# A change to a kernel

A Trainium2 kernel in Tile. Each change is traced through the code before it is run; then its result is given, and at the end why.

## The inputs

From the reference program:

~~~python
D_MODEL = 1024
BATCH = 1
SEQ = 1024
DEPTH = 1
DEC_BATCH = 1
DEC_SEQ = 64
PAST_LEN = 512
CHUNK = 64
LEFT_CHUNKS = 8
BAND = 512
N_HEADS_SB = 8
N_HEADS_CB = 8
HEAD_DIM = 64
WIDTH_SB = 512
WIDTH_CB = 512
REL_CLIP = 128
Q_BLOCK = 128
EPS = 1e-6
NEG_INF = -1e30
ATTN_SCALE = 0.125
IN_COLS = 6144
SPLIT_POINTS = (512, 1024, 1536, 2048, 2560, 3072, 3584, 4096, 5120)
kernel_name = "hybrid_stickbreak_chunkband_stream_step"
_drawn_inputs = setup_inputs
def setup_inputs(seed: int = 0) -> dict:
    key = jax.random.key(seed)
    ks = jax.random.split(key, 14)
    f = jnp.float32
    r = min(BAND, PAST_LEN)
    def nrm(k, shape, scale):
        return jax.random.normal(k, shape, f) * scale
    return {
        "x_prompt": nrm(ks[0], (BATCH, SEQ, D_MODEL), 1.0),
        "x_sample": nrm(ks[1], (DEC_BATCH, DEC_SEQ, D_MODEL), 1.0),
        "cache_sb_k": nrm(ks[2], (DEPTH, DEC_BATCH, PAST_LEN, N_HEADS_SB, HEAD_DIM), 1.0),
        "cache_sb_v": nrm(ks[3], (DEPTH, DEC_BATCH, PAST_LEN, N_HEADS_SB, HEAD_DIM), 1.0),
        "cache_cb_k": nrm(ks[4], (DEPTH, DEC_BATCH, r, N_HEADS_CB, HEAD_DIM), 1.0),
        "cache_cb_v": nrm(ks[5], (DEPTH, DEC_BATCH, r, N_HEADS_CB, HEAD_DIM), 1.0),
        "norm_w": 1.0 + nrm(ks[6], (DEPTH, D_MODEL), 0.05),
        "w_in": nrm(ks[7], (DEPTH, D_MODEL, IN_COLS), D_MODEL ** -0.5),
        "q_norm_w": 1.0 + nrm(ks[8], (DEPTH, HEAD_DIM), 0.05),
        "k_norm_w": 1.0 + nrm(ks[9], (DEPTH, HEAD_DIM), 0.05),
        "rel_bias": nrm(ks[10], (DEPTH, N_HEADS_CB, 2 * REL_CLIP + 1), 0.5),
        "w_proj_sb": nrm(ks[11], (DEPTH, WIDTH_SB, D_MODEL), WIDTH_SB ** -0.5),
        "w_proj_cb": nrm(ks[12], (DEPTH, WIDTH_CB, D_MODEL), WIDTH_CB ** -0.5),
        "w_out": nrm(ks[13], (DEPTH, D_MODEL, D_MODEL), D_MODEL ** -0.5),
    }
def setup_inputs(seed=0):
    import zlib
    import numpy as np
    out = dict(_drawn_inputs(seed))
    spreads = {}
    factors = {'cache_sb_k': 4.589, 'cache_cb_k': 3.275, 'q_norm_w': 8.0, 'rel_bias': 4.11}
    for name, (base, spread) in spreads.items():
        noise = np.random.default_rng([zlib.crc32(name.encode()), seed]).standard_normal(out[name].shape)
        drawn = base * np.exp(spread * noise) if base else spread * noise
        out[name] = jnp.asarray(drawn.astype(out[name].dtype))
    for name, factor in factors.items():
        out[name] = (out[name] * factor).astype(out[name].dtype)
    return out
~~~

## The kernel

This version passes the check below. Parts that the changes do not touch are left out, as marked.

~~~python
from contextlib import ExitStack
import concourse.bass as bass
import concourse.tile as tile
from concourse import mybir
from concourse._compat import with_exitstack
from concourse.masks import make_identity
F32 = mybir.dt.float32
F32R = mybir.dt.float32r
AF = mybir.ActivationFunctionType
OP = mybir.AluOpType
AX = mybir.AxisListType
PS = bass.MemoryType.PSUM
DR = bass.MemoryType.DRAM
D = 1024
KT = 8
NP = 1024
NS = 64
T = NP + NS
NT = 9
PAST = 512
NPAIR = 4
EPS = 1e-6
BIG = 1e30
CH = [(0, 384), (384, 768), (768, 1088)]
HF = T // 2
XC = [(0, 256), (256, HF)]
@with_exitstack
def hybrid_step_kernel(ctx: ExitStack, tc: tile.TileContext, x_prompt, x_sample, c_sbk, c_sbv, c_cbk, c_cbv,
                       norm_w, w_in, q_norm_w, k_norm_w, rel_bias, w_proj_sb, w_proj_cb, w_out,
                       y_p, y_s, o_sbk_p, o_sbv_p, o_cbk_p, o_cbv_p, o_sbk_s, o_sbv_s, o_cbk_s, o_cbv_s):
    nc = tc.nc
    V, A, G, TE, SP = nc.vector, nc.scalar, nc.gpsimd, nc.tensor, nc.sync
# ... lines 33 to 37 left out
    o_sbk_p, o_sbv_p, o_cbk_p, o_cbv_p, o_sbk_s, o_sbv_s, o_cbk_s, o_cbv_s = (
        a[0, 0].rearrange("t h d -> t (h d)")
        for a in (o_sbk_p, o_sbv_p, o_cbk_p, o_cbv_p, o_sbk_s, o_sbv_s, o_cbk_s, o_cbv_s))
    y_p, y_s = y_p[0], y_s[0]
    def rdma(out, in_):
        out, in_ = (a if isinstance(a, bass.AP) else a[:] for a in (out, in_))
        SP.dma_start(out.bitcast(F32), in_.bitcast(F32))
    def rows(t):
        return 128 if t < 8 else NS
    def tok(prompt, sample, t):
        return prompt[t * 128:(t + 1) * 128] if t < 8 else sample[:, :]
    def xc(t):
        return t * 128 if t < 4 else HF + (t - 4) * 128
    def pieces(a, b):
        out = []
        for c0, c1, n0 in ((0, 512, 0), (512, HF, NP), (HF, HF + 512, 512), (HF + 512, T, NP + 32)):
            x, y = max(a, c0), min(b, c1)
            if x < y:
                out.append((x - a, n0 + x - c0, y - x))
        return out
    dram = ctx.enter_context(tc.tile_pool(name="dram", bufs=1, space=DR))
    d_sbv = dram.tile([T, 512], F32, name="d_sbv")
    d_dv = dram.tile([T + PAST, 512], F32, name="d_dv")
    d_cbv = dram.tile([T, 512], F32, name="d_cbv")
    d_qT = {b: [dram.tile([128, 2, T], F32R, name=f"d_q{b}T{p}") for p in range(NPAIR)] for b in ("sb", "cb")}
    d_kT = {b: [dram.tile([128, 2, T], F32R, name=f"d_k{b}T{p}") for p in range(NPAIR)] for b in ("sb", "cb")}
    d_cT = {b: [dram.tile([128, 2, PAST], F32R, name=f"d_c{b}T{p}") for p in range(NPAIR)] for b in ("sb", "cb")}
    d_z = {b: [dram.tile([128, T], F32, name=f"d_z{b}{p}") for p in range(NPAIR)] for b in ("sb", "cb")}
    d_g = {b: [dram.tile([128, T], F32, name=f"d_g{b}{u}") for u in range(KT)] for b in ("sb", "cb")}
    d_o = {b: [[dram.tile([128, w], F32, name=f"d_o{b}{p}{h}") for h, w in enumerate((768, T - 768))]
               for p in range(NPAIR)] for b in ("sb", "cb")}
    d_rb = [dram.tile([128, 768], F32, name=f"d_rb{h}") for h in range(8)]
    consts = ctx.enter_context(tc.tile_pool(name="consts", bufs=1))
    def pad(pool, n):
        pool.tile([128, n // 4], F32, name=f"pad{n}", bufs=1)
    pad(consts, 96)
    ident = consts.tile([128, 128], F32, name="ident")
    make_identity(nc, ident)
    pad(consts, 64)
    wpool = ctx.enter_context(tc.tile_pool(name="wp", bufs=2))
    class Weights:
        def __init__(self):
            self.src, self.raw, self.sp = {}, {}, {}
        def load(self, key, pool, src, shape, extra="", nx=1):
            raw = pool.tile(shape, F32, name="wraw" + extra, bufs=nx if extra else 2)
            SP.dma_start(raw, src)
            self.raw[key] = (raw, pool, shape, extra)
        def hi(self, key):
            raw, pool, shape, extra = self.raw[key]
            h = pool.tile(shape, F32R, name="whi" + extra, bufs=2)
            A.activation(h, raw, AF.Copy)
            self.sp[key] = (h, None)
        def lo(self, key, eng=None):
            raw, pool, shape, extra = self.raw.pop(key)
            h = self.sp[key][0]
            l = pool.tile(shape, F32R, name="wlo" + extra, bufs=2)
            (eng or G).tensor_tensor(out=l, in0=raw, in1=h[:].bitcast(F32), op=OP.subtract)
            self.sp[key] = (h, l)
        def split(self, key, eng=None):
            self.hi(key)
            self.lo(key, eng)
    W = Weights()
    def load_unit(j):
        c = units[j][1]
        W.load(("u", j), wpool, w_in[:, c:c + 128].rearrange("(k p) n -> p k n", p=128), [128, KT, 128])
    xpool = ctx.enter_context(tc.tile_pool(name="xn", bufs=1, side="right"))
    x0 = xpool.tile([128, 4, T], F32R, name="xa")
    xm = xpool.tile([128, 2, 4, T], F32R, name="xm")
    x3 = xpool.tile([128, 4, T], F32R, name="xb")
    xhl = [[x0[:], xm[:, 0]], [xm[:, 1], x3[:]]]
    def xk(s, k):
        return xhl[s][k // 4][:, k % 4]
# ... lines 110 to 115 left out
    pairs += [("copy", 5120 + 128 * j, d_g["cb"][j:j + 2]) for j in range(0, 4, 2)]
    units = [("ev_act", 5120 + 128 * j, (AF.Copy, d_g["cb"][j])) for j in range(4, KT)]
    def put_t(dst, src):
        A.activation(dst[0], src, AF.Copy)
        V.tensor_tensor(out=dst[1], in0=src, in1=dst[0].bitcast(F32), op=OP.subtract)
    def make_t(tm, pool):
        x = lambda s, h, k, c: xhl[s][h][:, k, c * HF:(c + 1) * HF].bitcast(F32)
        def put(n, k, src):
            put_t([tm[n][s][:, k] for s in range(2)], src)
        def sub(a, b, k):
            d = pool.tile([128, HF], F32, name="d")
            V.tensor_tensor(out=d, in0=x(0, *a[:1], k, a[1]), in1=x(0, *b[:1], k, b[1]), op=OP.subtract)
            V.tensor_tensor(out=d, in0=d, in1=x(1, *a[:1], k, a[1]), op=OP.add)
            V.tensor_tensor(out=d, in0=d, in1=x(1, *b[:1], k, b[1]), op=OP.subtract)
            return d
        def less(h, c, d, k):
            e = pool.tile([128, HF], F32, name="d")
            V.tensor_tensor(out=e, in0=x(0, h, k, c), in1=d, op=OP.subtract)
            V.tensor_tensor(out=e, in0=e, in1=x(1, h, k, c), op=OP.add)
            return e
        def sums_of(k):
            d = sub((0, 1), (0, 0), k)
            yield 0, k, d
            d = less(1, 1, d, k)
            yield 1, k, d
            yield 3, k, less(1, 0, d, k)
            yield 2, k, sub((1, 1), (0, 1), k)
# ... lines 143 to 150 left out
    psF = ctx.enter_context(tc.tile_pool(name="af", bufs=2, space=PS))
    with ExitStack() as ph:
        sx = ExitStack()
        natx = sx.enter_context(tc.tile_pool(name="natx", bufs=2))
        pn = ph.enter_context(tc.tile_pool(name="pn", bufs=2, side="right"))
        p1x = ExitStack()
        p1 = p1x.enter_context(tc.tile_pool(name="p1", bufs=2))
        psA = ph.enter_context(tc.tile_pool(name="p1acc", bufs=1, space=PS))
        psT = ph.enter_context(tc.tile_pool(name="p1tr", bufs=2, space=PS))
        psK = ph.enter_context(tc.tile_pool(name="p1k", bufs=1, space=PS))
        TO = [8] + list(range(8))
        NB = [1024, 2560, 2816, 2048, 2304, 1280, 3072, 3328]
        nb = len(NB)
        xts, xns, hl, cks = {}, {}, {}, {}
        def load_x(t):
            xt = p1.tile([128, D], F32, name="xt", bufs=4)
            SP.dma_start(xt[:rows(t)], tok(x_prompt, x_sample, t))
            xts[t] = xt
        def load_nat(i, h):
            W.load((i, h), wpool if h == 0 else natx,
                   w_in[h * 512:(h + 1) * 512, NB[i]:NB[i] + 256].rearrange("(k p) n -> p k n", p=128),
                   [128, 4, 256], "" if h == 0 else "x")
        load_x(8)
        nw8 = pn.tile([8, 128], F32, name="nw8", bufs=1)
# ... lines 175 to 180 left out
        half = pn.tile([128, 8], F32, name="half", bufs=1)
        G.memset(half, -0.5)
        wqk = pn.tile([128, 2, 64], F32, name="wqk", bufs=1)
        rbs = {}
        def load_rb():
            rbs[0] = p1.tile([128, 8, 257], F32, name="ck", bufs=1)
            SP.dma_start(rbs[0], rel_bias[0:1].to_broadcast([128, 8, 257]))
        def make_rb(h):
            rb = rbs[0]
            rx = p1.tile([128, 768], F32, name="rx", bufs=3)
            V.tensor_scalar(rx[:, 0:512], rb[:, h, 256:257].to_broadcast([128, 512]), -1.0, None, op0=OP.mult)
            V.tensor_scalar(rx[:, 512:768], rb[:, h, 255::-1], -1.0, None, op0=OP.mult)
            SP.dma_start(d_rb[h], rx)
        def rsqrt(dst, src, scale, n):
            G.tensor_scalar(dst, src, scale, EPS, op0=OP.mult, op1=OP.add)
            G.tensor_tensor(out=dst, in0=dst, in1=half[:src.shape[0], :n], op=OP.pow)
        rst = {}
        def prep_s(t):
            r = rows(t)
            sq = p1.tile([128, D], F32, name="sq", bufs=1)
            ms = p1.tile([128, 1], F32, name="ms", bufs=4)
            rst[t] = p1.tile([128, 1], F32, name="rs", bufs=4)
            A.activation(sq[:r], xts[t][:r], AF.Square, accum_out=ms[:r])
            rsqrt(rst[t][:r], ms[:r], 1.0 / D, 1)
        def prep_a(t):
            r = rows(t)
            xt = xts.pop(t)
            xn = p1.tile([128, D], F32, name="xn", bufs=2)
            for c in (slice(0, 512), slice(512, D)):
                V.scalar_tensor_tensor(xn[:r, c], xt[:r, c], rst[t][:r], nw[:r, c], op0=OP.mult, op1=OP.mult)
            xns[t] = xn
        xs = pn.tile([128, KT, 128], F32R, name="xs", bufs=1)
        def prep_b(t):
            r = rows(t)
            xn = xns.pop(t)
            for hf in range(2):
                pt = psT.tile([128, 4, 128], F32, name="pt")
                for k in range(4):
                    TE.transpose(pt[:, k, :r], xn[:r, (hf * 4 + k) * 128:(hf * 4 + k + 1) * 128], ident[:r, :r])
                if t == 8:
                    s = xs[:, hf * 4:hf * 4 + 4]
                    A.activation(s[:, :, 0:64], pt[:, :, :r], AF.Copy)
                    V.tensor_tensor(out=s[:, :, 64:128], in0=pt[:, :, :r], in1=s[:, :, 0:64].bitcast(F32),
                                    op=OP.subtract)
                    continue
                h, l = (xhl[s][hf][:, :, xc(t):xc(t) + r] for s in range(2))
                A.activation(h, pt[:, :, :r], AF.Copy)
                V.tensor_tensor(out=l, in0=pt[:, :, :r], in1=h.bitcast(F32), op=OP.subtract)
        def fold(pool, ps):
            n = ps.shape[-1]
            lo = pool.tile([64, 256], F32, name="fl", bufs=1)
            A.activation(lo[:, :n], ps[64:128], AF.Copy)
            V.tensor_tensor(out=lo[:, :n], in0=ps[0:64], in1=lo[:, :n], op=OP.add)
            return lo
        def evac_nat(i, t, ps):
            r = rows(t)
            if t == 8:
                ps = fold(pn, ps)
            c0 = NB[i]
            grp = c0 // 512
            n0 = c0 % 512
            if grp in (2, 6):
                v = pn.tile([128, 256], F32, name="vst", bufs=3)
                A.activation(v[:r], ps[:r, :], AF.Copy)
# ... lines 245 to 253 left out
            sq = p1.tile([128, 256], F32, name="sqn")
            ms = p1.tile([128, 4], F32, name="msn")
            rs = p1.tile([128, 4], F32, name="rsn", bufs=3)
            qn = p1.tile([128, 4, 64], F32, name="qn", bufs=5)
            A.activation(qn[:r].rearrange("p h d -> p (h d)"), ps[:r, :], AF.Copy)
            A.activation(sq[:r], ps[:r, :], AF.Square)
            V.tensor_reduce(ms[:r], sq[:r].rearrange("p (h d) -> p h d", d=64), axis=AX.X, op=OP.add)
            rsqrt(rs[:r], ms[:r], 1.0 / 64, 4)
            return qn, rs
        def norm_nat(i, t, qn, rs):
            r = rows(t)
            n0 = NB[i] % 512
            isk = 1 if NB[i] // 512 == 5 else 0
            V.tensor_tensor(out=qn[:r], in0=qn[:r], in1=rs[:r, :, None].to_broadcast([r, 4, 64]), op=OP.mult)
            V.tensor_tensor(out=qn[:r], in0=qn[:r], in1=wqk[:r, None, isk, :].to_broadcast([r, 4, 64]),
                            op=OP.mult)
            if isk:
                if t == 8:
# ... lines 272 to 275 left out
        def post_nat(i, t, qn):
# ... lines 277 to 280 left out
            if t in (8, 4):
                hl[0] = p1.tile([128, 2, 2, 576], F32R, name="hl", bufs=3)
            h = hl[0]
            pt = psK.tile([128, 2, 128], F32, name="pk")
# ... lines 285 to 287 left out
            c = 512 if t == 8 else (t % 4) * 128
            o = slice(c, c + r)
            A.activation(h[:, :, 0, o], pt[:, :, :r], AF.Copy)
            V.tensor_tensor(out=h[:, :, 1, o], in0=pt[:, :, :r], in1=h[:, :, 0, o].bitcast(F32), op=OP.subtract)
            dst = (d_kT if isk else d_qT)["cb"]
# ... lines 293 to 297 left out
        def cache_load(b):
            src = c_sbk if b == "sb" else c_cbk
            ck = p1.tile([128, 4, 512], F32, name="ck", bufs=1)
            SP.dma_start(ck, src.rearrange("(t p) c -> p t c", p=128))
            cks[b] = ck
        def cache_pair(b, p):
            pt = psK.tile([128, 4, 128], F32, name="pc")
            for t in range(4):
                TE.transpose(pt[:, t], cks[b][:, t, p * 128:(p + 1) * 128], ident)
            h = p1.tile([128, 2, 512], F32R, name="hc", bufs=1)
            A.activation(h[:, 0], pt[:].rearrange("p t c -> p (t c)"), AF.Copy)
            V.tensor_tensor(out=h[:, 1], in0=pt[:].rearrange("p t c -> p (t c)"), in1=h[:, 0].bitcast(F32),
                            op=OP.subtract)
            rdma(d_cT[b][p], h)
        raws, blk, sums = {}, {}, {}
        def load_raw(n):
            if n >= 2 * len(pairs):
                if n == 2 * len(pairs):
                    load_unit(0)
                return
            i, h = divmod(n, 2)
            c = pairs[i][1]
            own = n % 3 == 2
            raws[n] = (natx if own else wpool).tile([128, 4, 256], F32, name="wrawx" if own else "wraw",
                                                    bufs=1 if own else 2)
            SP.dma_start(raws[n], w_in[h * 512:(h + 1) * 512, c:c + 256].rearrange("(k p) n -> p k n", p=128))
        def presum(n):
# ... lines 325 to 329 left out
            def total(x, y, op):
                d = ws.tile([128, 4, 128], F32, name="ws")
                V.tensor_tensor(out=d, in0=x, in1=y, op=op)
                return d[:]
            if s == 1:
                sums[1] = total(r1[:, :, b], r2[:, :, b], OP.add)
                sums[2] = total(sums[1], r1[:, :, a], OP.subtract)
            elif s == 4:
# ... lines 338 to 341 left out
        def prep(n):
            i, s = divmod(n, 7)
            if i >= len(pairs):
                return
            a, b = slice(0, 128), slice(128, 256)
            r1, r2 = raws[2 * i], raws[2 * i + 1] if s else None
            if s == 0:
# ... lines 349 to 353 left out
            else:
                src = sums[{1: 2, 2: 1, 4: 3, 6: 4}[s]]
            shape = [128, 2, 4, 128]
            if s in (2, 3, 4):
                t = natx.tile(shape, F32R, name="wlox" if s == 3 else "whix", bufs=2)
            else:
                t = wpool.tile(shape, F32R, name="whi" if s in (0, 5) else "wlo", bufs=2)
            A.activation(t[:, 0], src, AF.Copy)
            G.tensor_tensor(out=t[:, 1], in0=src, in1=t[:, 0].bitcast(F32), op=OP.subtract)
            blk[n] = t
# ... lines 364 to 366 left out
        idle = psK.tile([128, 4, 128], F32, name="pc")
        def beat(n):
            for k in range(n):
                TE.matmul(idle[:, k % 4], ident, ident, start=True, stop=True)
        beat(4)
        nwt = pn.tile([128, 8], F32, name="nwt", bufs=1)
        spread = [psF.tile([128, 512], F32, name="acc") for c in range(2)]
# ... lines 374 to 376 left out
        nw = p1.tile([128, D], F32, name="nw", bufs=1)
        for c in range(2):
            for k in range(4):
                TE.transpose(spread[c][:, k * 128:(k + 1) * 128],
                             nwt[:, 4 * c + k:4 * c + k + 1].to_broadcast([128, 128]), ident)
            V.tensor_copy(nw[:, c * 512:(c + 1) * 512], spread[c])
        beat(5)
        prep_s(8)
        prep_a(8)
        prep_s(0)
        prep_b(8)
        beat(3)
        prep_a(0)
        W.hi((0, 0))
        W.hi((0, 1))
        W.lo((0, 0), V)
        W.lo((0, 1), V)
        load_x(4)
        pend, raw1 = [], None
        def ready(j):
            if 2 < j < 7:
                prep_a(j + 1)
            prep_b(j)
            if j == 0:
                prep_s(1)
            if j < 3:
                prep_a(j + 1)
            if j + 2 < 8:
                prep_s(j + 2)
            if j + 5 < 8:
                load_x(j + 5)
        def product(ps, t, ns, k, n, first, last):
            w = W.sp[i, k // 4][n // (ns - 1)][:, k % 4]
            x = xs[:, k] if t == 8 else xk(n % 2, k)[:, xc(t):xc(t) + rows(t)]
            TE.matmul(ps, x, w, start=first, stop=last)
        for i in range(nb):
            for ti, t in enumerate(TO):
                r = rows(t)
                last = (i, ti) >= (nb - 1, NT - 3)
                ps = (psA if ti % 3 == 2 and not last else psF).tile([128, 512], F32, name="acc")[:, :256]
                ns = 2 if t == 8 else 3
                steps = [(k, n) for k in range(KT) for n in range(ns)]
                if i == 0:
                    steps.sort(key=lambda e: (e[1], e[0]))
                    if ti == 0:
                        part8, steps = steps[12:], steps[:12]
# ... lines 423 to 429 left out
                if i == 0 and ti == 0:
                    ps8 = ps
                    continue
                if i == 0 and ti == 1:
                    evac_nat(0, 8, ps8)
                if len(pend) >= 3 or (pend and pend[0][0] < i and ti > 3):
                    post_nat(*pend.pop(0))
                got = evac_nat(i, t, ps)
                if raw1:
# ... lines 439 to 459 left out
                if i >= 5 and p1x is not None and not pend and not raw1 and ti >= 3:
                    p1x.close()
                    p1x = None
                    tp = sx.enter_context(tc.tile_pool(name="tp", bufs=1))
                    pad(tp, 64)
                    tms = [[tp.tile([128, 4, HF], F32R, name=f"t{n}{s}") for s in "hl"] for n in range(4)]
                    ws = sx.enter_context(tc.tile_pool(name="ws", bufs=3))
                    tq = ph.enter_context(tc.tile_pool(name="tq", bufs=3))
# ... lines 468 to 497 left out
    with ExitStack() as ph:
        up = ph.enter_context(tc.tile_pool(name="a2u", bufs=3, side="right"))
        psB = ph.enter_context(tc.tile_pool(name="a2p", bufs=1, space=PS))
        LEAD, HB = 5, 4
        later = []
        def soon(n, f):
            later.append([n, f])
        def step():
            for e in later[:]:
                e[0] -= 1
                if e[0] < 0:
                    later.remove(e)
                    e[1]()
        def stores(pair, half, c, src, dst):
            a, b = XC[c]
            for o, n0, n in pieces(half * HF + a, half * HF + b):
                pair(dst[..., n0:n0 + n], src[..., o:o + n])
        def emit(i, w, half, c, src, ps):
# ... lines 516 to 518 left out
            if kind in ("sig", "silu", "copy"):
                sg = up.tile([128, 2, 288], F32R, name="hl", bufs=HB)[:, 0].bitcast(F32)
# ... lines 521 to 525 left out
            h = up.tile([128, 2, 288], F32R, name="hl", bufs=HB)
# ... lines 527 to 534 left out
            if ps:
                kf = up.tile([128, 288], F32, name="kf", bufs=2)
                V.tensor_copy(kf[:, :n], src[:, :n])
            def out():
                pt = psF.tile([128, 512], F32, name="acc")
                ko = up.tile([128, 2, 128], F32, name="ko", bufs=4)
# ... lines 541 to 543 left out
                if c == 1:
                    TE.transpose(pt[:32, 256:384], kf[:, 256:288], ident)
                    kos = up.tile([32, 128], F32, name="kos", bufs=2)
# ... lines 547 to 553 left out
        def dv_load(r0, rows_, cur, prev, c):
            a, b = (up.tile([128, 256], F32, name=x, bufs=3) for x in ("dva", "dvb"))
            if len(prev) == 1 and prev[0] is None:
                G.memset(a[0:1], 0.0)
                SP.dma_start(a[1:rows_], cur[0:rows_ - 1, c])
            else:
                o = 0
                for q in prev:
                    SP.dma_start(a[o:o + q.shape[0]], q[:, c])
                    o += q.shape[0]
            SP.dma_start(b[:rows_], cur[:, c])
            dvs.append((r0, rows_, c, a, b))
        def dv_sub():
            r0, r, c, a, b = dvs.pop(0)
            G.tensor_tensor(out=a[:r], in0=a[:r], in1=b[:r], op=OP.subtract)
            soon(0, lambda: SP.dma_start(d_dv[r0:r0 + r, c], a[:r]))
# ... lines 570 to 576 left out
        def dv_step(load):
            if load and dv_jobs:
                dv_load(*dv_jobs.pop(0))
            elif not load and (len(dvs) > 1 or dvs and not dv_jobs):
                dv_sub()
# ... lines 582 to 589 left out
        BANK = "1231223"
        for i in range(len(pairs)):
            bank, s1, u2, u3 = {}, {}, {}, {}
            for s in range(7):
# ... lines 594 to 604 left out
                for c, (a, b) in enumerate(XC):
                    m = b - a
                    if s < 3:
                        bank[BANK[s], c] = psB.tile([128, 512], F32, name=f"b{BANK[s]}{c}")
# ... lines 609 to 613 left out
                    if s == 0:
                        s1[c] = up.tile([128, 288], F32, name="s1")
                        A.activation(s1[c][:, :m], ps[:, :m], AF.Copy)
                    elif s in (1, 4):
                        u = up.tile([128, 288], F32, name="u2" if s == 1 else "u3")
# ... lines 619 to 637 left out
    ak = att.enter_context(tc.tile_pool(name="ak", bufs=2))
    pad(ak, 64)
    am = att.enter_context(tc.tile_pool(name="am", bufs=2))
    pad(am, 64)
    psZ = att.enter_context(tc.tile_pool(name="az", bufs=3, space=PS))
    psT = att.enter_context(tc.tile_pool(name="at", bufs=2, space=PS))
    psO = att.enter_context(tc.tile_pool(name="ao", bufs=1, space=PS))
    ab = att.enter_context(tc.tile_pool(name="ab", bufs=1))
    sbx = ExitStack()
    ax = sbx.enter_context(tc.tile_pool(name="axs", bufs=2))
    imp = ax.tile([128, NP], F32, name="imp", bufs=1)
    G.memset(imp[:, 0:896], 0.0)
    V.tensor_tensor_scan(imp[:, 896:1024], ident, ident, 0.0, op0=OP.max, op1=OP.max)
    ims = ax.tile([128, 576], F32, name="ims", bufs=1)
# ... lines 652 to 654 left out
    vl = ax.tile([128, NPAIR, 16], F32, name="vl", bufs=1)
    vrow = ax.tile([16, 512], F32, name="vrow", bufs=1)
    def load_vl():
        SP.dma_start(vrow[0:8], d_sbv[0:NP].rearrange("(t q) c -> t q c", q=128)[:, 127])
        SP.dma_start(vrow[8:9], d_sbv[T - 1:T])
    def make_vl():
        pt = psT.tile([128, 4, 128], F32, name="pt")
        for p in range(NPAIR):
            TE.transpose(pt[:, p, 0:9], vrow[0:9, p * 128:(p + 1) * 128], ident[0:9, 0:9])
        V.tensor_copy(vl[:, :, 0:9], pt[:, :, 0:9])
    deferred = []
    def flush(every=False):
        todo = deferred[:]
        deferred.clear()
        for n, f in todo:
            if n <= 0 or every:
                f()
            else:
                deferred.append((n - 1, f))
    def store_later(dst, src, n=0):
        deferred.append((0, lambda: G.dma_start(dst, src)))
    def place_k(dst, src, o0, o1, a, b):
        for hd in range(2):
            for m in range(2):
                rdma(dst[m * 64:m * 64 + 64, hd, a:b], src[hd * 64:hd * 64 + 64, m, o0:o1])
    def place_q(dst, src, o0, o1):
        for hd in range(2):
            h = slice(64 * hd, 64 * hd + 64)
            if o0 == NP:
                rdma(dst[h, :, h], src[h, :, o0:o1])
                continue
            for dup in range(2):
                rdma(dst[dup * 64:dup * 64 + 64, 2 * hd:2 * hd + 2, 0:o1 - o0], src[h, :, o0:o1])
    SQ, KS, VP, BI, st, wT, zts = {}, {}, {}, {}, {}, {}, {}
    sqs = am.tile([128, 2, 128], F32R, name="sqs", bufs=1)
    G.memset(sqs[:].bitcast(F32), 0.0)
    def alloc_q(key, ci):
        if ci == 3:
            SQ[key, 3] = sqs
        else:
            n = min(CH[ci][1], NP) - CH[ci][0]
            SQ[key, ci] = am.tile([128, 4, n], F32R, name=f"sq{ci}", bufs=2 if ci == 2 else 1)
        return SQ[key, ci]
    def alloc_k(key, s):
        if s:
            KS[key, 1] = ak.tile([128, 2, 576], F32R, name="kss", bufs=1)
        else:
            KS[key, 0] = ak.tile([128, 2, NP], F32R, name="ks", bufs=2)
        return KS[key, s]
    def load_v(b, p):
        src, cache, n0 = (d_dv, d_dv[NP:NP + PAST], NP + PAST) if b == "sb" else (d_cbv, c_cbv, NP)
        c = slice(p * 128, (p + 1) * 128)
        vp = am.tile([128, 8, 128], F32, name="vp", bufs=2)
        vs = am.tile([128, 5, 128], F32, name="vs", bufs=1)
        SP.dma_start(vp, src[0:NP, c].rearrange("(t q) c -> q t c", q=128))
        SP.dma_start(vs[:, 0:4], cache[:, c].rearrange("(t q) c -> q t c", q=128))
        SP.dma_start(vs[0:64, 4], src[n0:n0 + NS, c])
        VP[b, p] = (vp, vs)
    def load_q(b, p, ci):
        x, y = CH[ci] if ci < 3 else (NP, T)
        if ci < 3:
            y = min(y, NP)
        place_q(alloc_q((b, p), ci), d_qT[b][p][:], x, y)
    def load_k(b, p, s):
        if s:
            ks = alloc_k((b, p), 1)
            rdma(ks[:, :, 0:512], d_cT[b][p])
            rdma(ks[:, :, 512:576], d_kT[b][p][:, :, NP:T])
        else:
            place_k(alloc_k((b, p), 0), d_kT[b][p][:], 0, NP, 0, NP)
    def ev_act(func, dst, ci, a, b, ps):
        n = b - a
        sg = am.tile([128, 384], F32, name="sg", bufs=3)
        A.activation(sg[:, :n], ps[:, :n], func)
        for o, n0, m in pieces(a, b):
            store_later(dst[:, n0:n0 + m], sg[:, o:o + m])
    KIND = {"ev_act": ev_act}
# ... lines 732 to 747 left out
    def run_fill():
        for j, (kind, c, args) in enumerate(units):
            wh, wl = W.sp.pop(("u", j))
            for ci, (a, b) in enumerate(CH):
                ps = psF.tile([128, 512], F32, name="acc")
                for k in range(KT):
                    for n, (w, x) in enumerate(((wh, 0), (wh, 1), (wl, 0))):
                        TE.matmul(ps[:, :b - a], w[:, k], xk(x, k)[:, a:b], start=k == 0 and n == 0,
                                  stop=k == KT - 1 and n == 2)
                        if ci == k == n == 0 and j + 1 == len(units):
                            load_og("sb", 0, late["y"])
                            late["tbx"] = ExitStack()
                            late["tbp"] = late["tbx"].enter_context(tc.tile_pool(name="tbp", bufs=1, side="right"))
# ... lines 761 to 776 left out
        late["tbt"] = xpool.tile([128, KT, T], F32, name="xm")
# ... lines 778 to 781 left out
    def og(b, s, p):
        return xhl[s][s][:, p] if b == "sb" else late["og"][s][:, p]
    def tb(u):
        return late["tbt"][:, u]
    def load_proj(i):
        if i < 8:
            w = w_proj_sb if i < 4 else w_proj_cb
            c = (i % 4) * 256
            if i < 4:
                W.load(("p", i), wpool, w[:, c:c + 256].rearrange("(k p) n -> p k n", p=128), [128, 4, 256])
                return
            raw = wpool.tile([128, 4, 256], F32, name="wraw")
            for g in range(2):
                n = 512 * g + 128 * (i - 4)
                SP.dma_start(raw[:, :, 128 * g:128 * g + 128], w[:, n:n + 128].rearrange("(k p) n -> p k n", p=128))
            W.raw["p", i] = (raw, wpool, [128, 4, 256], "")
    ots = {}
    def load_og(b, ci, stage, ps=range(NPAIR)):
        a, e = CH[ci]
        for p in ps:
            if b == "sb":
                ots[ci, p] = stage.tile([128, 384], F32, name="ot", bufs=4)
            elif p % 2 == 0:
                t = stage.tile([128, 2, 384], F32, name="ot", bufs=2)
                ots[ci, p], ots[ci, p + 1] = t[:, 0], t[:, 1]
            SP.dma_start(ots[ci, p][:, :e - a], d_o[b][p][ci // 2][:, a - 768 * (ci // 2):e - 768 * (ci // 2)])
            when[b, ci, p] = tick[0]
    def og_hi(b, ci, p):
        a, e = CH[ci]
        A.activation(og(b, 0, p)[:, a:e], ots[ci, p][:, :e - a], AF.Copy)
    def og_lo(b, ci, p):
        a, e = CH[ci]
        ot = ots.pop((ci, p))
        (V if p % 2 and (b, ci) not in (("cb", 0), ("cb", 1)) else G).tensor_tensor(out=og(b, 1, p)[:, a:e], in0=ot[:, :e - a],
                                          in1=og(b, 0, p)[:, a:e].bitcast(F32), op=OP.subtract)
    def make_og(b, ci):
        for p in range(NPAIR):
            og_hi(b, ci, p)
            og_lo(b, ci, p)
    gts = {}
    def load_gate(pool, name, key, us, ci):
        a, e = CH[ci]
        gts[key] = pool.tile([128, 2, 384], F32, name=name, bufs=2)
        for w, d in enumerate(us):
            SP.dma_start(gts[key][:, w, :e - a], d[:, a:e])
    def proj_sb(pool):
# ... lines 828 to 831 left out
        for j, (i, ci) in enumerate(order):
# ... lines 833 to 839 left out
            for uu in range(2):
                cw = slice(uu * 128, uu * 128 + 128)
                ps = psF.tile([128, 512], F32, name="acc")
# ... lines 843 to 855 left out
    def load_gcb(j):
        if j < 12:
            i, ci = divmod(j, 3)
            load_gate(*((late["tbp"], "gt") if j % 4 < 2 else (late["y"], "ot")), ("cb", j),
                      (d_g["cb"][i], d_g["cb"][i + 4]), ci)
    def sig(j):
        if j < 12:
            a, e = CH[j % 3]
            t = gts["cb", j][:, :, :e - a]
            A.activation(t, t, AF.Sigmoid)
    def proj_cb(j):
# ... lines 867 to 878 left out
        if ci:
            ps = late["psB"].tile([128, 2, 512], F32, name=f"b{ci + 1}")
            pp = [ps[:, uu] for uu in range(2)]
        else:
            pp = [late["psA"].tile([128, 512], F32, name=f"b1{uu}") for uu in range(2)]
# ... lines 884 to 895 left out
    def kept(u, a, e):
        hh, hl = late["h"][u // 4]
        return hh[:, u % 4, a:e], hl[:, u % 4, a:e], tb(u)[:, a:e]
    def keep_hi(j):
        i, ci = divmod(j, 3)
        a, e = CH[ci]
        for u, z in ((i, 512), (i + 4, NP)):
            if a < min(e, z):
                hh, _, f = kept(u, a, min(e, z))
                A.activation(hh, f, AF.Copy)
    def keep_lo(j):
        i, ci = divmod(j, 3)
        a, e = CH[ci]
        for u, z in ((i, 512), (i + 4, NP)):
            if a < min(e, z):
                hh, hl, f = kept(u, a, min(e, z))
                G.tensor_tensor(out=hl, in0=f, in1=hh.bitcast(F32), op=OP.subtract)
    def sums_h(k):
        f, tk = late["tbt"], late["tk"][k]
        x = lambda h, c: f[:, k + 4 * h, 512 * c:512 * c + 512]
        d = [psF.tile([128, 512], F32, name="acc")[:] for _ in range(2)]
        def high(n):
            for j in range(2):
                A.activation(tk[:, 0, n + j], d[j], AF.Copy)
        def low(n):
            for j in range(2):
                V.tensor_tensor(out=tk[:, 1, n + j], in0=d[j], in1=tk[:, 0, n + j].bitcast(F32), op=OP.subtract)
# ... lines 923 to 927 left out
        V.tensor_tensor(out=d[1], in0=x(1, 1), in1=d[0], op=OP.subtract)
        V.tensor_tensor(out=d[0], in0=x(1, 0), in1=d[1], op=OP.subtract)
# ... lines 930 to 936 left out
    def fill(n):
        back = min(owed[0], 3)
        n += back
        owed[0] -= back
        while n > 0:
            if prog[0] == len(units) - 2 and "sb" not in late:
                owed[0] += n
                return
            v = next(gen, None)
            if not v:
                return
            n -= 1
    seq = [(b, p, t, hd) for b in ("sb", "cb") for p in range(NPAIR) for t in [8] + list(range(8))
           for hd in range(2) if t < 8 or hd == 0]
    def band(b, t):
        if t == 8:
            return 0, 576
        if b == "sb":
            return 0, (t + 1) * 128
        k0 = max(0, t - 4)
        return k0, (t + 1 - k0) * 128
    def qk(i):
        b, p, t, hd = seq[i]
        key = (b, p)
# ... lines 961 to 963 left out
        be = am.tile([128, NP], F32, name="be", bufs=5)
# ... lines 965 to 968 left out
        if b == "cb":
            kp = am.tile([128, 4], F32, name="sm", bufs=6)
            bt = BI[2 * p + hd] if t < 8 else BI["s", p]
            off = 0 if t == 8 else 640 - n
        for j, (x, y) in enumerate(hs):
            z = psZ.tile([128, 512], F32, name="z")
# ... lines 975 to 986 left out
    def soft(i):
        n = band(*seq[i][::2])[1]
        be, kp = st[i]
        j = 1 if n > 512 else 0
        A.activation(be[:, :n], be[:, :n], AF.Exp, bias=kp[:, j:j + 1], scale=-1.0, accum_out=kp[:, 2:3])
    def mid(i):
        b, p, t, hd = seq[i]
        r = 128
        k0, n = band(b, t)
        be, kp = st[i]
        if b == "sb":
            im = ims[:] if t == 8 else imp[:, NP - n:NP]
            V.tensor_tensor_scan(be[:r, n - 1::-1], be[:r, n - 1::-1], im[:, ::-1], 0.0, op0=OP.mult, op1=OP.max)
        else:
            V.reciprocal(kp[:r, 3:4], kp[:r, 2:3])
            A.activation(be[:r, :n], be[:r, :n], AF.Copy, scale=kp[:r, 3:4])
    def wbase(b, j):
        return max(0, 2 * j - 4) if b == "cb" and j < 4 else 0
    flip = [0]
    def tr(i):
# ... lines 1007 to 1017 left out
        for g, kbs in groups.items():
            wk = (b, p, j, hd, g)
            if wk not in wT:
                wT[wk] = ak.tile([128, 4, 256], F32, name="wT", bufs=6)
            w = wT[wk]
            pt = psT.tile([128, 4, 128], F32, name="pt")
# ... lines 1024 to 1038 left out
    def load_z(b, p, j):
        zt = ak.tile([128, 256], F32, name="zt", bufs=4)
        nq = 256 if j < 4 else 64
        SP.dma_start(zt[:, :nq], d_z[b][p][:, 256 * j:256 * j + nq])
        zts[b, p, j] = zt
    def av(b, p, j):
        o = psO.tile([128, 256], F32, name="o")
# ... lines 1046 to 1097 left out
    def load_bias(h):
        bt = ab.tile([128, 640], F32, name="bias", bufs=4)
        src = d_rb[h][0:1, 127:128]
        SP.dma_start(bt, bass.AP(tensor=src.tensor, offset=src.offset, ap=[[767, 128], [1, 640]]))
# ... lines 1102 to 1104 left out
        if h % 2:
            bs = BI["s", h // 2] = ab.tile([128, 576], F32, name="bsm", bufs=1)
# ... lines 1107 to 1118 left out
    FP = 180
# ... lines 1120 to 1129 left out
    LAG = 4
    avq = []
    for i in range(len(seq) + LAG + 2):
        m = 0
        if i < len(seq):
            b, p, t, hd = seq[i]
            if b == "cb" and p == 0 and t == 8 and hd == 0:
                sbx.close()
                yst = ExitStack()
                late["y"] = yst.enter_context(tc.tile_pool(name="ay", bufs=2))
# ... lines 1140 to 1175 left out
    hp = ctx.enter_context(tc.tile_pool(name="hp", bufs=1))
    wslot = lambda n, dt=F32: hp.tile([128, 4, 256], dt, name=f"wo{n}")
# ... lines 1178 to 1180 left out
    tk = late["tk"] = [hp.tile([128, 2, 4, 512], F32R, name=f"tk{k}") for k in range(3)]
    late["h"] = {0: [hp.tile([128, 4, 512], F32R, name=f"h0{s}") for s in "hl"]}
    m4 = ExitStack()
    gp = m4.enter_context(tc.tile_pool(name="ogc", bufs=1))
    late["og"] = [gp.tile([128, NPAIR, T], F32R, name=f"og{s}") for s in range(2)]
    late["y"] = m4.enter_context(tc.tile_pool(name="p4", bufs=2))
    oraw, oblk, osum = {}, {}, {}
    def w_quarter(i, r, w):
        c = 512 * i + 256 * w
        return w_out[512 * r:512 * r + 512, c:c + 256].rearrange("(k p) n -> p k n", p=128)
    def load_ow(n, pool, name, bufs=None):
        oraw[n] = pool.tile([128, 4, 256], F32, name=name, bufs=bufs)
        SP.dma_start(oraw[n], w_quarter(*n))
    _lp = load_proj
    def load_proj(i):
        if i < 8:
            _lp(i)
        else:
            load_ow((0, i - 8, 0), wpool, "wraw", 2)
    OP_ = [0, 3, 2, 1, 4, "b", 5, 6]
    def prep_o(n, eng=G):
# ... lines 1202 to 1206 left out
        def total(name, x, y, op):
            d = (late["ev"][1][:, 8:12] if name is None
                 else late["ow2"].tile([128, 4, 256], F32, name=name, bufs=1)[:])
            V.tensor_tensor(out=d, in0=x, in1=y, op=op)
            return d
# ... lines 1212 to 1221 left out
        if q % 4 < 2:
            h, l = (wpool.tile([128, 4, 256], F32R, name=x, bufs=2) for x in ("whi", "wlo"))
# ... lines 1224 to 1226 left out
        eng.tensor_tensor(out=l, in0=src, in1=h[:].bitcast(F32), op=OP.subtract)
        oblk[n] = (h, l)
    late["o"] = prep_o
    for ci in range(3):
# ... lines 1231 to 1233 left out
        if ci == 2:
# ... lines 1235 to 1237 left out
            late["h"][1] = [xpool.tile([128, 4, T], F32R, name=f"x{s}") for s in "ab"]
# ... lines 1239 to 1244 left out
    psA = late["psA"] = ctx.enter_context(tc.tile_pool(name="o5", bufs=1, space=PS))
    late["psB"] = m4.enter_context(tc.tile_pool(name="p5", bufs=1, space=PS))
# ... lines 1247 to 1270 left out
    psB = ctx.enter_context(tc.tile_pool(name="o6", bufs=1, space=PS))
    ow1 = late["ow"] = ctx.enter_context(tc.tile_pool(name="ow1", bufs=2))
    s1 = [ow1.tile([128, 2, 256], F32, name="s1", bufs=2) for _ in range(2)]
    hs = ow1.tile([128, KT, 128], F32R, name="hs", bufs=1)
    load_ow((0, 0, 1), ow1, "qraw", 2)
    load_ow((0, 1, 1), ow1, "qraw", 2)
    ow = late["ow2"] = ctx.enter_context(tc.tile_pool(name="ow2", bufs=2))
    slots = [ow.tile([128, 2, 256], F32, name="xr", bufs=2) for _ in range(2)]
    osum[1] = wsum[2][:]
    tk.append(ow1.tile([128, 2, 4, 512], F32R, name="tk3", bufs=1))
    def parts_hs():
        f = late["tbt"][:, :, NP:T]
        A.activation(hs[:, :, 0:64], f, AF.Copy)
        G.tensor_tensor(out=hs[:, :, 64:128], in0=f, in1=hs[:, :, 0:64].bitcast(F32), op=OP.subtract)
    def last_sums():
# ... lines 1286 to 1295 left out
        late["ev"] = xpool.tile([128, 34, 256], F32, name="xm")
        late["ev"] = [late["ev"][:, 17 * j:17 * j + 17] for j in range(2)]
    xrs = {}
    def load_r(i, w, half, c=0, eng=A):
        cs = slice(512 * i + 256 * w, 512 * i + 256 * w + 256)
        if half is None:
            xrs[i, w, None, 0] = ow.tile([64, 256], F32, name="xs", bufs=1)
            eng.dma_start(xrs[i, w, None, 0], x_sample[:, cs])
            return
        xr = xrs[i, w, half, c] = slots.pop(0)
        slots.append(xr)
        a = 512 * half + 256 * c
        eng.dma_start(xr, x_prompt[a:a + 256, cs].rearrange("(t q) n -> q t n", q=128))
    def store_y(i, w, half, c, y):
        cs = slice(512 * i + 256 * w, 512 * i + 256 * w + 256)
        a = 512 * half + 256 * c
        A.dma_start(y_p[a:a + 256, cs].rearrange("(t q) n -> q t n", q=128), y)
# ... lines 1313 to 1316 left out
    OB = {0: 1, 1: 2, 2: 3, 3: 1, 4: 2, 5: 2, 6: 3}
# ... lines 1318 to 1320 left out
    def parts():
        ev, ev2 = late["ev"]
        return ([ev[:, 2 * c:2 * c + 2] for c in range(2)], [ev[:, 4 + 2 * c:6 + 2 * c] for c in range(2)],
                [e[:, 12 + 2 * j:14 + 2 * j] for j in range(2) for e in (ev, ev2)])
    for i in range(2):
# ... lines 1326 to 1328 left out
        for q, s in enumerate(OP_):
# ... lines 1330 to 1332 left out
            if i == 0:
# ... lines 1334 to 1338 left out
                elif q == 6:
                    load_ow((1, 1, 1), ow1, "qraw", 2)
            wh, wl = oblk.pop(n)
            if n == 0:
                first = wh, wl
            for c in range(2) if s != "b" else ():
                if s < 3:
                    bank[OB[s], c] = (psB if s else psA).tile([128, 2, 256], F32, name=f"b{OB[s]}{c}")
                ps = bank[OB[s], c]
                for t in range(2):
                    ts_ = slice((2 * c + t) * 128, (2 * c + t) * 128 + 128)
                    for k in range(4):
                        for e, (xs_, wt_) in enumerate(((0, wh), (1, wh), (0, wl))):
# ... lines 1352 to 1354 left out
                if s == 0:
                    A.activation(s1[c], p, AF.Copy)
                    if n == 0 and c == 0:
                        next(tjobs)
# ... lines 1359 to 1364 left out
                elif s == 1:
                    V.tensor_tensor(out=u2[c], in0=p, in1=s1[c], op=OP.add)
                elif s == 4:
                    V.tensor_tensor(out=u3[c], in0=p, in1=s1[c], op=OP.add)
                    V.tensor_tensor(out=u3[c], in0=bank[3, c][:], in1=u3[c], op=OP.add)
                if s in (3, 4, 5, 6):
                    w, half = {3: (0, 0), 4: (1, 1), 5: (1, 0), 6: (0, 1)}[s]
                    ys.append(ys.pop(0))
                    y = ys[-1]
                    x = {3: xrs.pop((i, w, half, c)) if s == 3 else None, 4: None, 5: s1[c], 6: u2[c]}[s]
                    if s == 4:
                        p, x = u3[c], xrs.pop((i, 1, 1, c))
                    V.tensor_tensor(out=y, in0=p, in1=x, op=OP.add)
                    store_y(i, w, half, c, y)
            for s_, wh, wl in ([] if n == 0 else [(0,) + first, (3, wh, wl)] if n == 1 else
                               [(s, wh, wl)] if s in (0, 3, "b", 5) else []):
                w = 0 if s_ in (0, 3) else 1
                r = 0 if s_ in (0, "b") else 1
                if r == 0:
                    sam[w] = (psB.tile([128, 2, 256], F32, name="b20")[:, 0] if n < 2
                              else psF.tile([128, 512], F32, name="acc")[:, :256])
# ... lines 1386 to 1389 left out
                if r == 1:
                    cs = slice(512 * i + 256 * w, 512 * i + 256 * w + 256)
                    lo = ow.tile([64, 256], F32, name="fl", bufs=1)
                    A.activation(lo, sam[w][64:128], AF.Copy)
                    V.tensor_tensor(out=lo, in0=sam[w][0:64], in1=lo, op=OP.add)
                    V.tensor_tensor(out=lo, in0=lo, in1=xrs.pop((i, w, None, 0)), op=OP.add)
                    A.dma_start(y_s[:, cs], lo)
            if s == "b":
                for c in range(2):
                    for w, half, x in ((1, 0, s1), (0, 1, u2)):
                        V.tensor_tensor(out=x[c], in0=x[c], in1=xrs.pop((i, w, half, c)), op=OP.add)
                continue
            for nxt in {3: ((i, 1, 1),), 1: ((i, 1, 0),), 2: ((i, 0, 1),), 5: ((1, 0, 0),) if i == 0 else ()}.get(s, ()):
                for c in range(2):
# ... lines 1404 to 1408 left out
_INS = ['x_prompt', 'x_sample', 'cache_sb_k', 'cache_sb_v', 'cache_cb_k', 'cache_cb_v', 'norm_w', 'w_in',
        'q_norm_w', 'k_norm_w', 'rel_bias', 'w_proj_sb', 'w_proj_cb', 'w_out']
_OUTS = [(1, 1024, 1024), (1, 64, 1024),
         (1, 1, 1024, 8, 64), (1, 1, 1024, 8, 64), (1, 1, 512, 8, 64), (1, 1, 512, 8, 64),
         (1, 1, 64, 8, 64), (1, 1, 64, 8, 64), (1, 1, 64, 8, 64), (1, 1, 64, 8, 64)]
def kernel(**inputs):
# ... lines 1415 to 1420 left out
    for name in _INS:
        a = _np.ascontiguousarray(inputs[name])
        arrays[f"in_{name}_dram"] = a
        args.append(nc.dram_tensor(f"in_{name}_dram", a.shape, mybir.dt.from_np(a.dtype),
                                   kind="ExternalInput").ap())
    for i, shape in enumerate(_OUTS):
        args.append(nc.dram_tensor(f"out_{i}_dram", shape, F32, kind="ExternalOutput").ap())
# ... lines 1428 to 1432 left out
~~~

## The check

Each version is built for the chip and then run in the instruction-level simulator with its race detector on. The run must end, and the outputs must be finite and agree with the reference within bounds. A version can fail by a data race, a semaphore race, a deadlock, NaN or inf, wrong values, a read of memory that it has not written, or a refusal by the build. The simulator fills memory that was never written with NaN and refuses most reads of bytes that still belong to an earlier tile. Tile gives a tile its slot at its first write; tiles of one tag take their slots in the order in which the code first writes them, while other ready work may be reordered; a deadlock over slots is found when the kernel is built.

## Change 1, to the kernel above

~~~diff
--- before.py
+++ after.py
@@ -82,10 +82,12 @@
             raw = pool.tile(shape, F32, name="wraw" + extra, bufs=nx if extra else 2)
             SP.dma_start(raw, src)
             self.raw[key] = (raw, pool, shape, extra)
-        def hi(self, key):
+        def hi(self, key, cuts=1):
             raw, pool, shape, extra = self.raw[key]
             h = pool.tile(shape, F32R, name="whi" + extra, bufs=2)
-            A.activation(h, raw, AF.Copy)
+            for j in range(cuts):
+                k = slice(4 // cuts * j, 4 // cuts * (j + 1))
+                A.activation(h[:, k], raw[:, k], AF.Copy)
             self.sp[key] = (h, None)
         def lo(self, key, eng=None):
             raw, pool, shape, extra = self.raw.pop(key)
@@ -202,15 +204,17 @@
             rst[t] = p1.tile([128, 1], F32, name="rs", bufs=4)
             A.activation(sq[:r], xts[t][:r], AF.Square, accum_out=ms[:r])
             rsqrt(rst[t][:r], ms[:r], 1.0 / D, 1)
-        def prep_a(t):
+        def prep_a(t, halves=(0, 1)):
             r = rows(t)
-            xt = xts.pop(t)
-            xn = p1.tile([128, D], F32, name="xn", bufs=2)
-            for c in (slice(0, 512), slice(512, D)):
-                V.scalar_tensor_tensor(xn[:r, c], xt[:r, c], rst[t][:r], nw[:r, c], op0=OP.mult, op1=OP.mult)
-            xns[t] = xn
+            if t not in xns:
+                xns[t] = p1.tile([128, D], F32, name="xn", bufs=2)
+            for hf in halves:
+                c = slice(512 * hf, 512 * hf + 512)
+                V.scalar_tensor_tensor(xns[t][:r, c], xts[t][:r, c], rst[t][:r], nw[:r, c], op0=OP.mult, op1=OP.mult)
+            if halves[-1] == 1:
+                del xts[t]
         xs = pn.tile([128, KT, 128], F32R, name="xs", bufs=1)
-        def prep_b(t):
+        def prep_b(t, between=None):
             r = rows(t)
             xn = xns.pop(t)
             for hf in range(2):
@@ -220,6 +224,8 @@
                 if t == 8:
                     s = xs[:, hf * 4:hf * 4 + 4]
                     A.activation(s[:, :, 0:64], pt[:, :, :r], AF.Copy)
+                    if hf:
+                        between()
                     V.tensor_tensor(out=s[:, :, 64:128], in0=pt[:, :, :r], in1=s[:, :, 0:64].bitcast(F32),
                                     op=OP.subtract)
                     continue
@@ -240,8 +246,9 @@
             grp = c0 // 512
             n0 = c0 % 512
             if grp in (2, 6):
-                v = pn.tile([128, 256], F32, name="vst", bufs=3)
-                A.activation(v[:r], ps[:r, :], AF.Copy)
+                v = ps if t == 8 else pn.tile([128, 256], F32, name="vst", bufs=3)
+                if t < 8:
+                    A.activation(v, ps, AF.Copy)
                 dst = d_sbv if grp == 2 else d_cbv
                 SP.dma_start(dst[t * 128:t * 128 + r, n0:n0 + 256], v[:r])
                 if grp == 2:
@@ -384,10 +391,10 @@
         prep_s(8)
         prep_a(8)
         prep_s(0)
-        prep_b(8)
+        prep_b(8, lambda: prep_a(0, (0,)))
         beat(3)
-        prep_a(0)
-        W.hi((0, 0))
+        prep_a(0, (1,))
+        W.hi((0, 0), 2)
         W.hi((0, 1))
         W.lo((0, 0), V)
         W.lo((0, 1), V)
@@ -1374,6 +1381,13 @@
                     x = {3: xrs.pop((i, w, half, c)) if s == 3 else None, 4: None, 5: s1[c], 6: u2[c]}[s]
                     if s == 4:
                         p, x = u3[c], xrs.pop((i, 1, 1, c))
+                    if (i, s, c) == (1, 6, 1):
+                        a = 512 * half + 256 * c
+                        for t, eng in ((0, A), (1, A)):
+                            V.tensor_tensor(out=y[:, t], in0=p[:, t], in1=x[:, t], op=OP.add)
+                            eng.dma_start(y_p[a + 128 * t:a + 128 * t + 128,
+                                              512 * i + 256 * w:512 * i + 256 * w + 256], y[:, t])
+                        continue
                     V.tensor_tensor(out=y, in0=p, in1=x, op=OP.add)
                     store_y(i, w, half, c, y)
             for s_, wh, wl in ([] if n == 0 else [(0,) + first, (3, wh, wl)] if n == 1 else
~~~

### Trace

1. The hunks in order.
- `Weights.hi` gains `cuts`: the ScalarE copy into tag `whi` (bufs 2) is split along dim 1 in slices of `4 // cuts`.
- `prep_a` gains `halves`: the `xn` tile (tag `xn`, pool `p1`, bufs 2) is kept in the dict `xns` and written per 512-column half; `xts[t]` is deleted after half 1.
- `prep_b` gains `between`, called for `t == 8`, `hf == 1`, after the ScalarE copy into `xs`.
- `evac_nat`: for `t == 8` the value tile `v` is the result of `fold` (tag `fl`, pool `pn`, bufs 1) instead of a `vst` tile.
- Start-up order: `prep_a(0, (0,))` inside `prep_b(8)`, `prep_a(0, (1,))` after `beat(3)`, `W.hi((0, 0), 2)`.
- Last output step `(i, s, c) == (1, 6, 1)`: the add and the store to `y_p` are split over `t = 0, 1`.

2. `W.hi` with cuts. Does the slice cover the whole tile for every caller? `W.hi((0, 0), 2)`: shape `[128, 4, 256]` from `load_nat`; j = 0 gives `0:2`, j = 1 gives `2:4`. All four are written before `W.lo((0, 0), V)` reads `h[:]`.

With the default `cuts=1`, `k = slice(4 // 1 * 0, 4 // 1 * 1) = 0:4`. This is hard-coded to 4, where the old line copied the whole tile. The callers must be checked by shape.
- `load_nat`: `[128, 4, 256]`, covered.
- `load_proj`: `[128, 4, 256]` in both branches, covered.
- `load_unit`: `W.load(("u", j), wpool, ..., [128, KT, 128])` with `KT = 8`. Dim 1 has 8 entries, and `0:4` covers half.

3. Do the unit weights pass through `hi`? `run_fill` has `wh, wl = W.sp.pop(("u", j))`. In the printed class `self.sp[key]` is set only in `hi` and in `lo`, and `lo` reads `h = self.sp[key][0]` before it sets `self.sp[key]`, so `hi` must have run for `("u", j)`. `split` calls `self.hi(key)` with no `cuts`. The call itself lies in left-out lines. No integer `cuts` in the new formula reaches index 8 (j ≤ cuts − 1 gives an upper end of at most 4), and the diff touches no such call. `units` holds four entries, j = 4..7 of the gate columns, and `load_unit(0)` is issued from `load_raw` when `n == 2 * len(pairs)`.

So for key `("u", 0)`: `h = pool.tile([128, 8, 128], F32R, name="whi")`, 4096 bytes a partition. The copy writes `h[:, 0:4]`, bytes 0..2047. Bytes 2048..4095, `h[:, 4:8]`, get no write under this tile.

4. Who reads those bytes first? `lo` has `tensor_tensor(out=l, in0=raw, in1=h[:].bitcast(F32), op=OP.subtract)`, which reads all 4096 bytes. After it, `run_fill` reads `w[:, k]` for `k in range(KT)`, so `wh[:, 4]` to `wh[:, 7]` are matmul operands as well.

What do bytes 2048..4095 of that slot hold? Tag `whi` in `wpool` has two slots. Earlier tiles of the tag: `W.hi((i, 0))` of shape `[128, 4, 256]` (4096 bytes, fully written) over the `nb = 8` column blocks, and in `prep` the tiles `[128, 2, 4, 128]` for `s in (0, 5)` (4096 bytes, both halves written by `A.activation(t[:, 0], ...)` and the GpSimd subtract). Both slots have therefore been filled by earlier tiles. The upper half of the unit's slot still belongs to an earlier tile, and the simulator refuses such a read. The failure is a refused read rather than NaN carried along. This holds on every schedule, at the subtract in `lo` for unit 0.

5. `prep_a` and the dict. Start-up by hand: `prep_a(8)` makes `xns[8]` (slot A of `xn`), writes both halves, deletes `xts[8]`. `prep_s(0)` makes `rst[0]` from `xts[0]`. `prep_b(8)` pops `xns[8]`. At `hf = 1`, `between()` runs `prep_a(0, (0,))`: `0 not in xns`, a new tile, slot B, columns 0..511; `halves[-1] == 0`, so `xts[0]` stays. `prep_a(0, (1,))` finds `xns[0]`, writes 512..1023, deletes `xts[0]`. `ready(0)` calls `prep_b(0)`, which pops a tile with both halves written. For j = 0..6 `ready` calls `prep_a(j + 1)` with default halves on a key not in `xns`, as before. `prep_b(8)` is called once, with `between` given, since `ready` only sees 0..7 by its guards; its call site is left out. The dict logic is sound.

6. Slots and waits for the moved write. `xn` has two slots; tile 8 holds one, tile 0 takes the free one, so the first write waits on no release. It needs `rst[0]` (from `prep_s(0)`, traced earlier, GpSimd `rsqrt`) and `nw`. Its VectorE neighbours: before it, the subtract for `hf = 0`; after it, the subtract for `hf = 1` reading `pt`. `rst[0]` depends on ScalarE's Square and GpSimd only, neither of which waits on the later subtract. No cycle forms. The `xt` tag has four slots and tile 0 is held until half 1, at the same point in the code as before.

7. `evac_nat` for `t == 8`. `fold` returns `lo`, an SBUF tile `[64, 256]` from `pn`, so the DMA source `v[:r]` with `r = 64` is SBUF. That matters because the Trainium skill, "PSUM — Partial Sum Buffer", states that DMA cannot reach PSUM. `n = 256`, so all columns are written. Tag `fl` has one slot: the next `fold` is nine tiles later and waits for release by the DMAs, which Tile tracks as accessors. For `t < 8`, `A.activation(v, ps, AF.Copy)` has `[128, 256]` on both sides. The remaining output stores in this branch are left out; they use `v` by name.

8. The split final store. `OB[6] = 3`, `w, half = (0, 1)`, `i = 1`, `c = 1`: `a = 768`, rows 768..895 and 896..1023, columns 512..767. `store_y` mapped row `t * 128 + q` to `y[q, t]`; the new DMAs give the same mapping. `x = u2[c]` is `[128, 2, 256]`. The lines defining `p` and `ys` are left out; the old whole-tile add with `x` implies equal element counts, and the printed `bank` tile and the slices in `parts` are `[128, 2, 256]`. One PSUM input only. `continue` skips just the old add and store inside the `c` loop, so the outputs remain covered.

9. Weighing. Steps 5 to 8 find nothing wrong in the printed lines. Steps 2 to 4 find a certain fault: the hard-coded 4 leaves `h[:, 4:8]` of each `[128, 8, 128]` unit tile unwritten, and `lo` reads it whole. The build has no shape mismatch to object to, as both copy operands are `[128, 4, 128]`. The forecast is a refused read of bytes belonging to an earlier `whi` tile; NaN or wrong values would follow only if that read were let through.

Verdict before the run: it reads memory that it has not written, or goes out of bounds (chance of passing: 3 in 100).

### Result

The version read memory that it had not written, or went out of bounds.

~~~text
RuntimeError: Attempt to read data for sbuf tensor whi_7079 (id: 796) accessed memory that's potentially conflicting with
  - whi_6774 (line 367, id: 768)
~~~

## Trying a fix

Steps 2 to 4 found this fault. The message names the sbuf tensor whi_7079 (id: 796) as the one read and whi_6774 (line 367, id: 768) as the earlier tile of that tag whose bytes still conflict. A repair must take the slices from the tile's own dim 1, 4 or 8, so that every caller's copy is whole.

~~~diff
--- before.py
+++ after.py
@@ -87,5 +87,5 @@
             h = pool.tile(shape, F32R, name="whi" + extra, bufs=2)
             for j in range(cuts):
-                k = slice(4 // cuts * j, 4 // cuts * (j + 1))
+                k = slice(shape[1] // cuts * j, shape[1] // cuts * (j + 1))
                 A.activation(h[:, k], raw[:, k], AF.Copy)
             self.sp[key] = (h, None)
~~~

With `shape[1]` the default call copies 0:8 of a unit tile and 0:4 of the others, and `W.hi((0, 0), 2)` still gives 0:2 and 2:4, so `lo` and the matmuls read written bytes only. No tile or slot is added. What remains is a second fault behind the first, in left-out lines that use `v` in `evac_nat` or define `p` and `y` at the last store; the printed lines show none. Chance of passing: 88 in 100.

The patched version passed the check.

The run confirms that slices taken from `shape[1]` remove the refused read; it does not test the other hunks alone, and the patched version was not run on a chip. The patch cures the fault and gives up no part of the change. The forecast places the definition of `y` in left-out lines, but `y = ys[-1]` is printed; the making of `ys` is left out. The bounds cover dim 1 wherever `cuts` divides it, as at each printed call. The forecast's "must" is too strong: one whole-tile copy whenever `cuts` is 1, with the slices of 4 kept for `W.hi((0, 0), 2)`, would also write every byte that the printed callers need.

## Why change 1 failed

The deciding rule comes from the code and the check: every byte that a VectorE or GpSimd `tensor_tensor`, such as the subtract in `lo`, reads through a tile must first have been written under that tile. The whole-tile read in `lo` also stands in the kernel before the change, where `A.activation(h, raw, AF.Copy)` protected it by copying whatever shape the caller had loaded.

On a chip the numbers would likely suffer too (not run): apart from rounding, for k = 4..7 `wh` holds the slot's leftover values h (after a `prep` tile, its low parts `t[:, 1]`) and `wl` is raw − h, so the products h·xh + h·xl + (raw − h)·xh give raw·xh + h·xl in place of raw·(xh + xl), an error the size of the low part.

The trace in hindsight. Steps 2 to 4 decided it, and they hold. Step 3 inferred the call of `hi` on `("u", j)` from `W.sp.pop(("u", j))`, the call itself being left out; the result fits it, and the read was refused rather than giving NaN. Step 5 says that `ready` sees only 0..7 by its guards, but its call `prep_b(j)` has no guard, so the range rests on the left-out call site. Steps 7 and 8 rested on left-out stores and on lines that define `p` and `ys`. The patched version keeps the `prep_a`, `prep_b`, `evac_nat` and final-store edits and passes, which agrees with steps 5 to 8 in the simulator, though no run tested these hunks one by one. The trace named no second fault, and none showed.

To carry over. When a whole-tile write in a shared helper becomes a loop over slices, check the slice bounds against the shape that every caller passes, including callers that use the default argument, and against the helper's later whole-tile reads.
